# A change to a kernel

A Trainium2 kernel in raw Bass. Each change is traced through the code before it is run; then its result is given, and at the end why.

## The inputs

From the reference program:

~~~python
D_MODEL = 1024
BATCH = 1
SEQ = 1024
DEPTH = 1
HEAD_DIM = 64
Q_BLOCK = 128
EPS = 1e-6
A_HEADS = 8
A_W = A_HEADS * HEAD_DIM
B_HEADS = 8
B_W = B_HEADS * HEAD_DIM
B_Q_RANK = 256
B_KV_RANK = 128
IDX_HEADS = 8
IDX_DIM = 32
IDX_TOPK_MAX = 256
C_GROUPS = ((128, 1), (512, 4), (2048, 16))
C_HEADS_PER_GROUP = 4
C_HEADS = C_HEADS_PER_GROUP * len(C_GROUPS)
C_W = C_HEADS * HEAD_DIM
IN_WIDTHS = (A_W, A_W, A_W, A_HEADS, A_W,
             B_Q_RANK, B_KV_RANK, IDX_DIM, IDX_HEADS, B_W,
             C_W, C_W, C_W, C_W,
             D_MODEL, D_MODEL, D_MODEL)
D_IN = sum(IN_WIDTHS)
kernel_name = "hybrid_fox_dsa_dilated_gated"
F32 = jnp.float32
_drawn_inputs = setup_inputs
def setup_inputs(seed: int = 0) -> dict:
    key = jax.random.key(seed)
    ks = jax.random.split(key, 16)
    nrm = lambda k, shape, fan_in: jax.random.normal(k, shape, F32) * (fan_in ** -0.5)
    return {
        "x": jax.random.normal(ks[0], (BATCH, SEQ, D_MODEL), F32),
        "norm_g": 1.0 + 0.05 * jax.random.normal(ks[1], (DEPTH, D_MODEL), F32),
        "w_in": nrm(ks[2], (DEPTH, D_MODEL, D_IN), D_MODEL),
        "b_forget": 1.0 + 0.5 * jax.random.normal(ks[3], (DEPTH, A_HEADS), F32),
        "g_cq": 1.0 + 0.05 * jax.random.normal(ks[4], (DEPTH, B_Q_RANK), F32),
        "w_uq": nrm(ks[5], (DEPTH, B_Q_RANK, B_W), B_Q_RANK),
        "w_uq_idx": nrm(ks[6], (DEPTH, B_Q_RANK, IDX_HEADS * IDX_DIM), B_Q_RANK),
        "g_ckv": 1.0 + 0.05 * jax.random.normal(ks[7], (DEPTH, B_KV_RANK), F32),
        "w_ukv": nrm(ks[8], (DEPTH, B_KV_RANK, 2 * HEAD_DIM), B_KV_RANK),
        "w_a": nrm(ks[9], (DEPTH, A_W, D_MODEL), A_W),
        "w_b": nrm(ks[10], (DEPTH, B_W, D_MODEL), B_W),
        "w_c": nrm(ks[11], (DEPTH, C_W, D_MODEL), C_W),
        "w_o": nrm(ks[12], (DEPTH, D_MODEL, D_MODEL), D_MODEL),
        "final_g": 1.0 + 0.05 * jax.random.normal(ks[13], (D_MODEL,), F32),
    }
def setup_inputs(seed=0):
    import zlib
    import numpy as np
    out = dict(_drawn_inputs(seed))
    spreads = {}
    factors = {'g_ckv': 6.884}
    for name, (base, spread) in spreads.items():
        noise = np.random.default_rng([zlib.crc32(name.encode()), seed]).standard_normal(out[name].shape)
        drawn = base * np.exp(spread * noise) if base else spread * noise
        out[name] = __import__('jax').numpy.asarray(drawn.astype(out[name].dtype))
    for name, factor in factors.items():
        out[name] = (out[name] * factor).astype(out[name].dtype)
    return out
~~~

## The kernel

This version passes the check below. Parts that the changes do not touch are left out, as marked.

~~~python
from contextlib import ExitStack
import numpy as np
import concourse.bass as bass
from concourse import mybir
P = 128
D = 1024
T = 1024
KC = D // P
TB = T // P
HALF = 512
HD = 64
A_HEADS, B_HEADS, C_HEADS, IDX_HEADS = 8, 8, 12, 8
IDX_DIM = 32
TOPK = 256
ROUNDS = TOPK // 8
EPS = 1e-6
SCALE = HD ** -0.5
C_GROUPS = ((128, 1), (512, 4), (2048, 16))
NEG = -1e30
CAUSAL = -1e38
TAKEN = -3e38
SELECT_US = {"c": (0.8, 0.8), "c_merge": (0.6, 0.0), "a": (0.0, 2.4)}
WIDTHS = (("qa", 512), ("ka", 512), ("va", 512), ("fa", 8), ("za", 512), ("cq", 256), ("ckv", 128), ("kidx", 32),
# ... lines 24 to 28 left out
D_IN = at
F32, F32R, BF16 = mybir.dt.float32, mybir.dt.float32r, mybir.dt.bfloat16
ALU = mybir.AluOpType
ACTF = mybir.ActivationFunctionType
AX = mybir.AxisListType
RAW = 3
SPL = 3
PTS = 4
NCH = {"a": 4, "b": 4, "c": 6}
def c_slope(h):
    return float(np.float32(2.0 ** (-8.0 * (h + 1) / C_HEADS)))
def build_plan():
    plan, uses, blocks = [], [0] * 4, []
    count = {"ring": 0, "tp": 0, "hs": 0, "S": 0, "unit": 0, "stage": 0, "z": 0}
    tiles, unit_of_tp, units_seen, y_turn_of = {}, [], [], []
    def use(b):
        uses[b] += 1
        return b, uses[b] - 1
    def ring():
        count["ring"] += 1
        return use(2 + count["ring"] % 2)
    def nxt(name, n=1):
        count[name] += n
        return count[name] - n
    def step(kind, **kw):
        plan.append((kind, kw))
        return kw
    later, defer = [], [False]
    def flush_later():
        while later:
            later.pop(0)()
    def tile_pieces(kind, c, src, chunks=KC, **kw):
        u = [use(0), use(1)]
        tiles[kind, c] = u
        def read(th):
            name = kind[0] if kind[0] in "zgw" and len(kind) == 2 else kind
            if name == "z":
                step("z", c=c, u=u, th=th, zn=nxt("z"), **kw)
                if th:
                    for t in range(2):
                        step("z_split", c=c, th=t, zn=count["z"] - 2 + t, hs=nxt("hs"), br=kw["br"])
            else:
                step(name, c=c, u=u, th=th, **kw)
        for base in range(0, chunks, 4):
            nk = min(4, chunks - base)
            last = base + nk == chunks
            blocks.append(dict(kind=kind, nk=nk, c=c, base=base, last=last, done=u[1]))
            n = len(blocks) - 1
            for th in range(2):
                step("block", n=n, base=base, nk=nk, u=u[th], th=th, first=base == 0, last=last, src=src)
                if last:
                    later.append(lambda th=th: read(th))
                    if not defer[0]:
                        flush_later()
                yield
    def tile(*args, **kw):
        for _ in tile_pieces(*args, **kw):
            pass
    fill, owed = [], [0.0]
    def pump(pieces):
        owed[0] += pieces
        while owed[0] >= 1 and fill:
            owed[0] -= 1
            flush_later()
            try:
                next(fill[0])
            except StopIteration:
                fill.pop(0)
                owed[0] += 1
        if not fill:
            owed[0] = 0.0
    def flush():
        while fill:
            pump(1)
        flush_later()
# ... lines 104 to 135 left out
    def attend(br, after):
        units, before = [], {}
        for ch in range(NCH[br]):
            def v_turns(ch=ch):
                flush()
                for half in range(2):
                    tiles["V" + br, ch, half] = ring()
                    step("v_turn", br=br, ch=ch, half=half, use=tiles["V" + br, ch, half])
                fill.extend(qkv(br, ch + 1) if ch + 1 < NCH[br] else after())
            at = len(units)
            before.setdefault(at, []).append(v_turns)
            for hh in range(2):
                if br == "a":
                    def bcast(h=2 * ch + hh):
                        tiles["negc", h] = [ring(), ring()]
                        step("c_bcast", h=h, u=tiles["negc", h])
                    before.setdefault(max(0, len(units) - 1), []).append(bcast)
                for b in range(TB):
                    W = {0: P * min(b + 1, 2), 1: P * (b % 2 + 1), 2: P}[ch // 2] if br == "c" else P * (b + 1)
                    units.append(dict(br=br, ch=ch, hh=hh, b=b, W=W))
        softmax_run(units, before, 0.8)
        flush()
    def qkv(br, ch):
        return [tile_pieces(w + br, ch, "h") for w in "qkv"]
    def merge(br):
        n = NCH[br]
        for c in range(n):
            share = [ring(), ring()] if br == "c" else None
            if br == "c":
                step("share", c=c, u=share)
            yield from tile_pieces("z" + br, c, "h", br=br, share=share)
        for c in range(KC):
            yield from tile_pieces("g" + br, c, "h", br=br)
            yield from tile_pieces("w" + br, c, "y", chunks=n, br=br, gate=tiles["g" + br, c])
    step("phase", name="x")
    for th in range(2):
        for kc in range(KC):
            step("x_turn", kc=kc, th=th, use=use(kc % 4), hs=nxt("hs"))
    step("phase", name="small")
    tile("cq", 0, "h")
    tile("cq", 1, "h")
    tile("ckv", 2, "h")
    tile("small", 0, "h")
    fill.extend(qkv("c", 0))
    pump(1)
    for name, first, n in (("cq", 0, 2), ("ckv", 2, 1)):
        step("rms", name=name, first_chunk=first, n=n, u=[ring(), ring()], hs=nxt("hs", 2 * n))
        pump(1)
    step("forget")
    step("natural", u=[ring(), ring()])
    pump(1)
    step("phase", name="index")
    step("b_k", u=[ring(), ring()], hs=nxt("hs", 2))
    step("b_v", u=[ring()])
    for h in range(IDX_HEADS + 1):
        if h < IDX_HEADS:
            step("i_q", h=h, u=[ring(), ring()], hs=nxt("hs", 2))
            low_of_h = count["hs"]
        if h:
            for i in range(2, TB):
                step("i_dots", h=h - 1, i=i, S=nxt("S"), n=(h - 1) * 6 + i - 2, low=prev_low)
                if i == 4:
                    pump(1)
        prev_low = low_of_h
        if h < B_HEADS:
            step("b_q", h=h, u=[ring(), ring()], hs=nxt("hs", 2))
    step("phase", name="c")
    attend("c", lambda: qkv("a", 0))
    step("phase", name="c_stats")
    for g in range(3):
        for half in range(2):
            step("stat_turn", g=g, half=half, use=ring())
    step("stat_back", use=ring())
    for half in range(2):
        step("share_turn", half=half, use=ring())
    step("phase", name="c_merge")
    for _ in merge("c"):
        pass
    step("phase", name="a")
    attend("a", lambda: [])
    step("phase", name="b")
# ... lines 217 to 222 left out
    for _ in merge("b"):
# ... lines 224 to 227 left out
        for cc in range(KC):
# ... lines 229 to 231 left out
def hybrid_layer_kernel(nc, x, norm_g, w_in, b_forget, g_cq, w_uq, w_uq_idx, g_ckv, w_ukv, w_a, w_b, w_c, w_o, final_g,
                        out):
    plan, blocks, info = build_plan()
    tiles, units = info["tiles"], info["units"]
    with ExitStack() as ctx:
        def sb(name, shape, dt=F32, es=ctx):
            return es.enter_context(nc.sbuf_tensor(name, shape, dt))
        def psum(name, cols):
            return ctx.enter_context(nc.psum_tensor(name, [P, cols], F32))
        def sem(name):
            return ctx.enter_context(nc.semaphore(name))
        hs = sb("hs", [P, 2, KC, T], F32R)
# ... lines 244 to 264 left out
        def at(kib, name, shape, dt=F32):
            with ExitStack() as es:
                if kib:
                    sb(name + "_below", [P, int(kib * 256)], F32, es)
                return sb(name, shape, dt, es)
        xn, junk = at(0, "xn", [P, TB, D]), at(36, "junk", [P, D])
        cq_hl, ckv_hl = at(0, "cq_hl", [P, 2, 2, T], F32R), at(16, "ckv_hl", [P, 2, T], F32R)
        ix_hl = at(52, "ix_hl", [P, 2, 2, IDX_HEADS, 4, IDX_DIM], F32R)
        uq_hl = at(68, "uq_hl", [P, 2, 2, B_HEADS, 2, HD], F32R)
        ukv_hl, kidx_hl = at(84, "ukv_hl", [P, 2, 3, HD], F32R), at(36, "kidx_hl", [P, T], F32R)
        c_raw = [at(k, f"c_raw{n}", [P, T]) for n, k in enumerate((28, 32, 48))]
        c_tmp, small = at(40, "c_tmp", [P, 2, T]), at(86, "small", [P, T])
        uq_raw, ix_raw = at(90, "uq_raw", [P, 2, B_HEADS, HD]), at(94, "ix_raw", [P, 2, IDX_HEADS, IDX_DIM])
        ukv_raw, ones = at(96, "ukv_raw", [P, 2, HD]), at(96.5, "ones", [P, P])
        iq_st, bq_st, relu_t = at(40, "iq_st", [P, 2, T], F32R), at(32, "bq_st", [P, T], F32R), at(86, "relu_t", [P, 2, T])
        v_st = at(94, "v_st", [P, TB, HD])
        Y = {"c": at(0, "yc", [P, 6, T]), "a": at(0, "ya", [P, 4, T]), "b": at(64, "yb", [P, 4, T])}
        Q = {"c": [at(k, f"qc{k}", [P, T]) for k in (24, 36)], "a": [at(k, f"qa{k}", [P, T]) for k in (80, 16)]}
        K = {"c": [at(k, f"kc{k}", [P, T]) for k in (28, 40)], "a": [at(k, f"ka{k}", [P, T]) for k in (84, 20)]}
        V = {"c": [at(k, f"vc{k}", [P, TB, P]) for k in (32, 44)], "a": [at(k, f"va{k}", [P, TB, P]) for k in (88, 24)],
             "b": at(96, "vb", [P, TB, HD])}
        VT = {"c": at(48, "vtc", [P, T]), "a": at(92, "vta", [P, T])}
        PR = {"c": at(52, "pc", [P, 2, 2 * P]), "a": at(28, "pa", [P, 2, T]), "b": at(32, "pb", [P, 2, T])}
        PT = {"c": at(54, "ptc", [P, PTS, 4, P]), "a": at(36, "pta", [P, PTS, 4, P]), "b": at(40, "ptb", [P, PTS, 4, P])}
# ... lines 289 to 295 left out
        YH = {"c": at(0, "ych", [P, 6, T], F32R), "a": at(0, "yah", [P, 4, T], F32R), "b": at(64, "ybh", [P, 4, T], F32R)}
        YL = {"c": at(24, "ycl", [P, 6, T], F32R), "a": at(16, "yal", [P, 4, T], F32R), "b": at(0, "ybl", [P, 4, T], F32R)}
        tm = at(48, "tm", [P, 4, HALF])
        ms = at(56, "ms", [P, 2, T])
        mT = at(16, "mT", [P, KC, T])
# ... lines 301 to 304 left out
        bank = [psum(f"bank{i}", HALF) for i in range(4)]
# ... lines 306 to 308 left out
        qb_dram = nc.dram_tensor("qb_scratch", [B_HEADS, P, T], F32R, kind="Internal").ap()
        kb_dram = nc.dram_tensor("kb_scratch", [P, 2, T], F32R, kind="Internal").ap()
        vb_dram = nc.dram_tensor("vb_scratch", [P, TB, HD], F32, kind="Internal").ap()
        m_dram = nc.dram_tensor("merged_scratch", [KC, P, T], F32, kind="Internal").ap()
# ... lines 313 to 315 left out
        pw_in = sem("pw_in")
        raw_in = [sem(f"raw_in{i}") for i in range(RAW)]
        w_high, w_low, w_used = sem("w_high"), sem("w_low"), sem("w_used")
        bank_full = [sem(f"bank_full{i}") for i in range(4)]
        bank_free = [sem(f"bank_free{i}") for i in range(4)]
        s_full, s_free, logit_ready = sem("s_full"), sem("s_free"), sem("logit_ready")
        high_ready, low_ready = sem("high_ready"), sem("low_ready")
# ... lines 323 to 325 left out
        pw_high, pw_low = sem("pw_high"), sem("pw_low")
# ... lines 327 to 332 left out
        z_tanh, z_mul, mixed = sem("z_tanh"), sem("z_mul"), sem("mixed")
        kv_in, qb_in = sem("kv_in"), [sem(f"qb_in{i}") for i in range(2)]
        bias_b = sem("bias_b")
        m_high, m_low, o_full, o_free, res_ready = (sem(n) for n in ("m_high", "m_low", "o_full", "o_free", "res_ready"))
# ... lines 337 to 339 left out
        def full(eng, u):
            eng.wait_ge(bank_full[u[0]], u[1] + 1)
        def freed(eng, u):
            eng.wait_ge(bank_free[u[0]], u[1] + 1)
        def claim(pe, u):
            if u[1]:
                pe.wait_ge(bank_free[u[0]], u[1])
        def phase_end(eng, name, k):
            eng.drain().then_inc(ended[name], 1)
            if name != "pe":
                for other in ended:
                    if other != name:
                        eng.wait_ge(ended[other], k)
        def block_done(eng, n):
            if blocks[n]["last"]:
                full(eng, blocks[n]["done"])
            else:
                eng.wait_ge(w_used, sum(not b["last"] for b in blocks[:n + 1]))
# ... lines 358 to 361 left out
            def cols(w, col, width=P):
                return w[rows, col:col + width].rearrange("(k p) c -> p k c", p=P)
# ... lines 364 to 374 left out
        def v_tokens(br, ch, t, b):
            g = ch // 2 if br == "c" else 0
            if g == 1:
                return t.rearrange("q (x r) -> q r x", r=4)[:, b // 2, (b % 2) * P:(b % 2 + 1) * P]
            return t[:, b * P:(b + 1) * P]
        def score_of(i):
            o = P * i * (i + 1) // 2
            return score[:, o:o + P * (i + 1)]
        def logit_bias(u):
            if u["br"] == "a":
                return negc[:, u["hh"], 0:u["W"]]
            if u["br"] == "b":
                return score_of(u["b"])
            return bmc[:, u["hh"], 0:P] if u["ch"] // 2 == 2 else bmc[:, u["hh"], 2 * P - u["W"]:2 * P]
        def stats_of(u):
            if u["br"] == "c":
                h4 = 2 * (u["ch"] % 2) + u["hh"]
                return stat[:, u["ch"] // 2, u["b"], 0, h4:h4 + 1], stat[:, u["ch"] // 2, u["b"], 1, h4:h4 + 1]
            k = u["unit"] % 8
            return nmax[:, k:k + 1], den[:, k:k + 1]
        steps = {}
        for kind, a in plan:
            steps.setdefault(kind, []).append(a)
        last_low = {"w" + br: max(z["hs"] for z in steps["z_split"] if z["br"] == br) + 1 for br in "cab"}
        split_of = {(z["br"], z["c"], z["th"]): z["hs"] for z in steps["z_split"]}
        mix_base = {"a": 0, "b": 2 * KC}
        b_low = max(r["hs"] for r in steps["rms"]) + 2
        last_S, last_pv, last_unit = {}, {}, {}
        for u in units:
            last_S[u["br"], u["ch"]] = u["S"]
# ... lines 405 to 409 left out
        def turned_room(eng, grp):
            if grp["tp"] >= PTS:
                full(eng, info["unit_of_tp"][grp["tp"] - PTS]["pv"])
        def stage_room(eng, u):
            if u["b"] % 4 == 0 and u["stage"] >= 2:
                full(eng, info["y_turns"][u["stage"] - 2])
# ... lines 416 to 444 left out
        def _(pool):
            g = nc.gpsimd
            chain = [0]
            def then(ins):
                chain[0] += 1
                ins.then_inc(pool_consts, 1)
                pool.wait_ge(pool_consts, chain[0])
# ... lines 452 to 471 left out
            for kind, a in plan:
# ... lines 473 to 504 left out
                elif kind == "b_v":
                    freed(pool, a["u"][0])
                    pool.dma_start(vb_dram, v_st[:]).then_inc(kv_spilled, 16)
                elif kind == "b_q":
                    pool.wait_ge(low_ready, a["hs"] + 2)
                    pool.dma_start(qb_dram[a["h"]], bq_st[:]).then_inc(spilled, 16)
                elif kind == "logits" and a["br"] == "b" and a["b"] == 0:
                    for h in ([0, 1] if a["h"] == 0 else [a["h"] + 1] if a["h"] + 1 < B_HEADS else []):
# ... lines 513 to 529 left out
        def _(pe):
            def split_product(out_, wh, wl, mh, ml, start, stop):
                pe.matmul(out_, wh, mh, start=start, stop=False)
                pe.matmul(out_, wh, ml, start=False, stop=False)
                return pe.matmul(out_, wl, mh, start=False, stop=stop)
            k = 0
            for kind, a in plan:
# ... lines 537 to 549 left out
                elif kind == "block":
# ... lines 551 to 566 left out
                    if a["last"]:
                        ins.then_inc(bank_full[th], 1)
                    elif th == 1:
                        ins.then_inc(w_used, 1)
                elif kind == "rms":
                    pe.wait_ge(rms_sq, 1 if a["name"] == "cq" else 2)
                    pe.wait_ge(ones_ready, 1)
                    for th, u in enumerate(a["u"]):
# ... lines 575 to 580 left out
                    for u in tiles["small", 0]:
# ... lines 582 to 596 left out
                elif kind == "b_v":
                    u = a["u"][0]
                    claim(pe, u)
                    for b in range(TB):
                        tk = slice(b * P, (b + 1) * P)
                        ins = split_product(bank[u[0]][:, b * HD:(b + 1) * HD], ckv_hl[:, 0, tk], ckv_hl[:, 1, tk],
                                            ukv_hl[:, 0, 2, :], ukv_hl[:, 1, 2, :], True, True)
                    ins.then_inc(bank_full[u[0]], 1)
                elif kind in ("b_q", "i_q"):
                    w = (uq_hl if kind == "b_q" else ix_hl)
                    for th, u in enumerate(a["u"]):
                        claim(pe, u)
                        ts = slice(th * HALF, (th + 1) * HALF)
                        for c in range(2):
                            ins = split_product(bank[u[0]][:], w[:, 0, c, a["h"]], w[:, 1, c, a["h"]],
                                                cq_hl[:, 0, c, ts], cq_hl[:, 1, c, ts], c == 0, c == 1)
                        ins.then_inc(bank_full[u[0]], 1)
                elif kind == "i_dots":
                    if a["i"] == 2:
                        pe.wait_ge(low_ready, a["low"])
# ... lines 617 to 619 left out
                    W = (a["i"] + 1) * P
# ... lines 621 to 769 left out
        def _(act):
            A = nc.scalar.activation
            chain = [0]
            done = [0]
            def then(ins):
                chain[0] += 1
                ins.then_inc(act_chain, 1)
                act.wait_ge(act_chain, chain[0])
            def split_high(upto):
                while done[0] < min(upto, len(blocks)):
                    n = done[0]
                    b = blocks[n]
                    done[0] += 1
                    act.wait_ge(raw_in[n % RAW], loads[n][1])
                    if b["kind"] == "wo":
                        dst = wo_hl[b["half"]][:, 0, b["c"], :]
                        src = w_raw[:, n % RAW].rearrange("p k c -> p (k c)")
                    else:
                        if n >= SPL:
                            block_done(act, n - SPL)
                        dst, src = w_hl[:, n % SPL, 0, 0:b["nk"], :], w_raw[:, n % RAW, 0:b["nk"], :]
                    A(dst, src, ACTF.Copy).then_inc(w_high, 1)
            k = 0
            for kind, a in plan:
                if kind == "phase":
# ... lines 795 to 803 left out
                            act.wait_ge(var_ready, th + 1)
                            hb = slice(4 * th, 4 * th + 4)
                            A(rstd[:, 1, hb], rstd[:, 0, hb], ACTF.Sqrt).then_inc(sd_ready, 1)
                    if a["name"] == "small":
                        act.wait_ge(pw_in, 48)
                        for r in range(2):
                            A(uq_hl[:, 0, :, :, r, :], uq_raw[:], ACTF.Copy)
                        for r in range(4):
                            ins = A(ix_hl[:, 0, :, :, r, :], ix_raw[:], ACTF.Copy)
                        for r, s in ((0, 0), (1, 0), (2, 1)):
                            ins = A(ukv_hl[:, 0, r, :], ukv_raw[:, s, :], ACTF.Copy)
                        ins.then_inc(pw_high, 1)
                elif kind == "x_turn":
                    full(act, a["use"])
                    A(hs[:, 0, a["kc"], a["th"] * HALF:(a["th"] + 1) * HALF], bank[a["use"][0]][:], ACTF.Copy,
# ... lines 819 to 822 left out
                elif kind in ("cq", "ckv", "small"):
                    th = a["th"]
                    full(act, a["u"][th])
                    dst = small[:] if kind == "small" else c_raw[a["c"]][:]
                    A(dst[:, th * HALF:(th + 1) * HALF], bank[th][:], ACTF.Copy).then_inc(bank_free[th], 1)
                elif kind == "rms":
                    for c in range(a["n"]):
                        ch = a["first_chunk"] + c
                        for u in tiles["cq" if ch < 2 else "ckv", ch]:
# ... lines 832 to 838 left out
                        act.wait_ge(rms_var, kk + 1)
                        v = c_tmp[:, 0, th * HALF:(th + 1) * HALF]
                        A(v, v, ACTF.Sqrt).then_inc(rms_sd, 1)
                    for c in range(a["n"]):
                        ch = a["first_chunk"] + c
                        act.wait_ge(rms_y, ch + 1)
                        dst = ckv_hl[:, 0, :] if ch == 2 else cq_hl[:, 0, ch, :]
# ... lines 846 to 851 left out
                    for u in tiles["small", 0]:
# ... lines 853 to 867 left out
                    A(v_st[:].rearrange("p b d -> p (b d)"), bank[u[0]][:], ACTF.Copy).then_inc(bank_free[u[0]], 1)
                elif kind in ("b_q", "i_q"):
                    h = a["h"]
                    if kind == "b_q":
                        if h:
                            act.wait_ge(spilled, 16 * h)
                        dst, scale = bq_st[:], SCALE * 2.0 ** (h + 1)
                    else:
                        if h < 2:
                            act.wait_ge(kv_spilled, 32)
                        else:
                            act.wait_ge(s_full, 6 * (h - 1))
                        dst, scale = iq_st[:, h % 2, :], 1.0
                    for th, u in enumerate(a["u"]):
                        full(act, u)
                        A(dst[:, th * HALF:(th + 1) * HALF], bank[u[0]][:], ACTF.Copy, scale=scale).then_inc(high_ready, 1)
                elif kind == "i_dots":
                    act.wait_ge(s_full, a["S"] + 1)
                    if a["n"] >= 2:
                        act.wait_ge(relu_used, a["n"] - 1)
                    W = (a["i"] + 1) * P
# ... lines 889 to 932 left out
                      scale=-1.0, accum_out=dn).then_inc(s_free, 1)
                elif kind == "turn":
                    for grp in a["groups"]:
                        if grp["tp"] % 2:
                            full(act, grp["use"])
                            turned_room(act, grp)
                            b = grp["use"][0]
# ... lines 940 to 995 left out
                elif kind == "g":
# ... lines 997 to 1002 left out
                    else:
                        act.wait_ge(mixed, mix_base[br] + 2 * (c - 2) + th + 1)
                    A(tm[:, 2 * (c % 2) + th, :], bank[th][:], ACTF.Tanh, scale=0.5).then_inc(bank_free[th], 1)
                elif kind == "final":
                    for cc in range(KC):
                        A(hs[:, 0, cc, :], mT[:, cc, :], ACTF.Copy, scale=0.25).then_inc(m_high, 1)
                        split_high(a["first"] + cc + 1)
                    act.wait_ge(m_low, KC)
                    split_high(a["first"] + 2 * KC)
                    for b in range(TB):
# ... lines 1013 to 1017 left out
        def _(dve):
# ... lines 1019 to 1021 left out
            def then(ins):
                chain[0] += 1
                ins.then_inc(dve_chain, 1)
                dve.wait_ge(dve_chain, chain[0])
            def split_low(upto):
                while done[0] < min(upto, len(blocks)):
                    n = done[0]
                    b = blocks[n]
                    done[0] += 1
                    dve.wait_ge(w_high, n + 1)
                    if b["kind"] == "wo":
                        hi, lo = wo_hl[b["half"]][:, 0, b["c"], :], wo_hl[b["half"]][:, 1, b["c"], :]
                        src = w_raw[:, n % RAW].rearrange("p k c -> p (k c)")
                    else:
                        hi, lo = w_hl[:, n % SPL, 0, 0:b["nk"], :], w_hl[:, n % SPL, 1, 0:b["nk"], :]
                        src = w_raw[:, n % RAW, 0:b["nk"], :]
                    v.tensor_tensor(lo, src, hi.bitcast(F32), ALU.subtract).then_inc(w_low, 1)
            rounds = [(i, r) for i in range(2, TB) for r in range(ROUNDS)]
            credit, at_round = [0.0], [0]
            def select(us):
                credit[0] += us
                while at_round[0] < len(rounds):
                    i, r = rounds[at_round[0]]
                    cost = 2 * P * (i + 1) / 960 + 0.2
                    if credit[0] < cost:
                        return
                    credit[0] -= cost
                    at_round[0] += 1
                    if r == 0:
                        dve.wait_ge(pool_causal, i - 1)
                    then(v.max(top8[:], score_of(i)))
                    then(v.match_replace(score_of(i), top8[:], score_of(i), TAKEN))
                    if r == ROUNDS - 1:
                        then(v.tensor_scalar(score_of(i), score_of(i), 0.66 * TAKEN, NEG, ALU.is_ge, ALU.mult))
                        dve.wait_ge(pool_srow, 1)
                        then(v.scalar_tensor_tensor(score_of(i), score_of(i), float(-P * i), srow[:, 0:P * (i + 1)],
                                                    ALU.add, ALU.add))
            def low_of(dst, src, hi):
                v.tensor_tensor(dst, src, hi.bitcast(F32), ALU.subtract).then_inc(low_ready, 1)
            rate = (0.0, 0.0)
            k = 0
            for kind, a in plan:
                if kind == "phase":
# ... lines 1065 to 1069 left out
                    if a["name"] == "x":
                        v.memset(ones[:], 1.0).then_inc(ones_ready, 1)
                        for th in range(2):
# ... lines 1073 to 1077 left out
                            for i in range(4 * th, 4 * th + 4):
                                v.tensor_scalar(xn[:, i, :], xn[:, i, :], rstd[:, 2, i:i + 1], None,
                                                ALU.mult).then_inc(xs_ready, 1)
                        dve.wait_ge(consts_in, 64)
                    if a["name"] == "small":
                        dve.wait_ge(pw_high, 1)
                        for r in range(2):
                            ins = v.tensor_tensor(uq_hl[:, 1, :, :, r, :], uq_raw[:], uq_hl[:, 0, :, :, r, :].bitcast(F32),
                                                  ALU.subtract)
                        ins.then_inc(pw_low, 1)
                        for r in range(4):
                            ins = v.tensor_tensor(ix_hl[:, 1, :, :, r, :], ix_raw[:], ix_hl[:, 0, :, :, r, :].bitcast(F32),
                                                  ALU.subtract)
                        ins.then_inc(pw_low, 1)
                        for r, s in ((0, 0), (1, 0), (2, 1)):
                            ins = v.tensor_tensor(ukv_hl[:, 1, r, :], ukv_raw[:, s, :], ukv_hl[:, 0, r, :].bitcast(F32),
                                                  ALU.subtract)
                        ins.then_inc(pw_low, 1)
                    rate = SELECT_US.get(a["name"], (0.0, 0.0))
                    if a["name"] == "a":
                        dve.wait_ge(pool_consts, 2)
# ... lines 1099 to 1112 left out
                    if a["th"] == 0:
                        split_low(min(a["n"] + SPL, info["first_wo"]))
                    select(rate[0])
                elif kind == "rms":
                    width = P * a["n"]
                    for th, u in enumerate(a["u"]):
                        full(dve, u)
# ... lines 1120 to 1124 left out
                    for th, u in enumerate(a["u"]):
                        dve.wait_ge(rms_var, n0 + th + 1)
                        dve.sem_inc(bank_free[u[0]], 1)
                    for c in range(a["n"]):
                        ch = a["first_chunk"] + c
                        v.scalar_tensor_tensor(c_raw[ch][:], c_raw[ch][:], gq[:, ch:ch + 1], c_tmp[:, 0, :], ALU.mult,
                                               ALU.mult).then_inc(rms_y, 1)
# ... lines 1132 to 1162 left out
                elif kind in ("b_q", "i_q"):
                    q_t = bq_st[:] if kind == "b_q" else iq_st[:, a["h"] % 2, :]
                    spans = ((64, 128),) if kind == "b_q" else ((32, 64), (96, 128))
                    scale = SCALE * 2.0 ** (a["h"] + 1) if kind == "b_q" else 1.0
                    for th, u in enumerate(a["u"]):
                        ts = slice(th * HALF, (th + 1) * HALF)
                        dve.wait_ge(high_ready, a["hs"] + th + 1)
                        for p0, p1 in spans:
                            ins = v.scalar_tensor_tensor(q_t[p0:p1, ts], bank[u[0]][p0:p1, :], scale,
                                                         q_t[p0:p1, ts].bitcast(F32), ALU.mult, ALU.subtract)
                        ins.then_inc(low_ready, 1)
                    for th, u in enumerate(a["u"]):
                        dve.wait_ge(low_ready, a["hs"] + th + 1)
                        dve.sem_inc(bank_free[u[0]], 1)
                elif kind == "i_dots":
                    W, i = (a["i"] + 1) * P, a["i"]
                    dve.wait_ge(s_free, a["S"] + 1)
# ... lines 1180 to 1199 left out
                                           stats_of(a)[0]).then_inc(logit_ready, 1)
                elif kind == "turn":
                    for grp in a["groups"]:
                        if grp["tp"] % 2 == 0:
                            full(dve, grp["use"])
                            turned_room(dve, grp)
                            b = grp["use"][0]
                            v.tensor_copy(PT[a["br"]][:, grp["tp"] % PTS, 0:grp["nc"], :].rearrange("p c q -> p (c q)"),
                                          bank[b][:, 0:grp["nc"] * P]).then_inc(bank_free[b], 1)
# ... lines 1209 to 1256 left out
                elif kind == "w":
# ... lines 1258 to 1266 left out
                    else:
                        v.scalar_tensor_tensor(gate, gate, 1.0, bank[th][:], ALU.add, ALU.mult).then_inc(bank_free[th], 1)
                        freed(dve, a["u"][th])
                        dve.wait_ge(m_loaded[c % 2], 16 * ((KC // 2 if br == "b" else 0) + c // 2 + 1))
                        v.tensor_tensor(mT[:, c, ts] if br == "b" else so_far, so_far, gate, ALU.add).then_inc(mixed, 1)
                elif kind == "final":
                    for cc in range(KC):
                        dve.wait_ge(m_high, cc + 1)
                        v.scalar_tensor_tensor(hs[:, 1, cc, :], mT[:, cc, :], 0.25, hs[:, 0, cc, :].bitcast(F32), ALU.mult,
                                               ALU.subtract).then_inc(m_low, 1)
                        split_low(a["first"] + cc + 1)
                    split_low(a["first"] + 2 * KC)
                    dve.wait_ge(xo_in, 16 * TB)
# ... lines 1280 to 1293 left out
_INS = ["x", "norm_g", "w_in", "b_forget", "g_cq", "w_uq", "w_uq_idx", "g_ckv", "w_ukv", "w_a", "w_b", "w_c", "w_o",
        "final_g"]
_OUTS = [((1, T, D), "float32")]
def kernel(**inputs):
# ... lines 1298 to 1303 left out
    for name in _INS:
        a = _np.ascontiguousarray(inputs[name])
        arrays[f"in_{name}_dram"] = a
        args.append(nc.dram_tensor(f"in_{name}_dram", a.shape, _mybir.dt.from_np(a.dtype), kind="ExternalInput").ap())
    for i, (shape, dtype) in enumerate(_OUTS):
        dt = _mybir.dt.from_np(_np.dtype(dtype))
        args.append(nc.dram_tensor(f"out_{i}_dram", shape, dt, kind="ExternalOutput").ap())
# ... lines 1311 to 1314 left out
~~~

## The check

Each version is built for the chip and then run in the instruction-level simulator with its race detector on. The run must end, and the outputs must be finite and agree with the reference within bounds. A version can fail by a data race, a semaphore race, a deadlock, NaN or inf, wrong values, a read of memory that it has not written, or a refusal by the build. The simulator fills memory that was never written with NaN and refuses most reads of bytes that still belong to an earlier tile. The race detector takes semaphore waits and drains, with what follows from them, as order. Queue order serves between TensorE's matmuls and transposes, except in the row-tile case below; on another engine it does not order a compute instruction's write after an earlier compute instruction's read, whatever the distance. It also counts as data races, when nothing orders them, two engines on one PSUM bank and 32-partition quadrant, reads included; two matmuls from different row tiles of one tiling mode into one bank and quadrant; and two Pool instructions in which different Q7 cores both read or both write the same 16 partitions, the cores being counted from each operand's start partition. A wait on an engine's compute instruction covers its earlier compute instructions. Most reads of SBUF or PSUM bytes last written under another tensor's name are refused, padding included.

## Change 1, to the kernel above

~~~diff
--- before.py
+++ after.py
@@ -160,13 +160,22 @@
     def merge(br):
         n = NCH[br]
         for c in range(n):
-            share = [ring(), ring()] if br == "c" else None
-            if br == "c":
-                step("share", c=c, u=share)
-            yield from tile_pieces("z" + br, c, "h", br=br, share=share)
+            share = []
+            pieces = tile_pieces("z" + br, c, "h", br=br, share=share)
+            for k, _ in enumerate(pieces):
+                if k == 1 and br == "c":
+                    share.extend([ring(), ring()])
+                    yield
+                    step("share", c=c, u=share)
+                else:
+                    yield
+        yield from tile_pieces("g" + br, 0, "h", br=br)
         for c in range(KC):
-            yield from tile_pieces("g" + br, c, "h", br=br)
+            if c + 1 < KC:
+                yield from tile_pieces("g" + br, c + 1, "h", br=br)
             yield from tile_pieces("w" + br, c, "y", chunks=n, br=br, gate=tiles["g" + br, c])
+            if br == "b" and c == KC - 2:
+                step("m_split", chunks=range(KC - 2))
     step("phase", name="x")
     for th in range(2):
         for kc in range(KC):
@@ -174,43 +183,44 @@
     step("phase", name="small")
     tile("cq", 0, "h")
     tile("cq", 1, "h")
-    tile("ckv", 2, "h")
-    tile("small", 0, "h")
-    fill.extend(qkv("c", 0))
-    pump(1)
+    fill.extend([tile_pieces("ckv", 2, "h"), tile_pieces("small", 0, "h")] + qkv("c", 0))
     for name, first, n in (("cq", 0, 2), ("ckv", 2, 1)):
-        step("rms", name=name, first_chunk=first, n=n, u=[ring(), ring()], hs=nxt("hs", 2 * n))
-        pump(1)
+        step("rms_sum", name=name, first_chunk=first, n=n, u=[ring(), ring()])
+        pump(4)
+        step("rms_norm", name=name, first_chunk=first, n=n, hs=nxt("hs", 2 * n))
     step("forget")
     step("natural", u=[ring(), ring()])
-    pump(1)
+    pump(4)
     step("phase", name="index")
     step("b_k", u=[ring(), ring()], hs=nxt("hs", 2))
     step("b_v", u=[ring()])
+    low = {}
     for h in range(IDX_HEADS + 1):
-        if h < IDX_HEADS:
-            step("i_q", h=h, u=[ring(), ring()], hs=nxt("hs", 2))
-            low_of_h = count["hs"]
-        if h:
-            for i in range(2, TB):
-                step("i_dots", h=h - 1, i=i, S=nxt("S"), n=(h - 1) * 6 + i - 2, low=prev_low)
-                if i == 4:
-                    pump(1)
-        prev_low = low_of_h
-        if h < B_HEADS:
-            step("b_q", h=h, u=[ring(), ring()], hs=nxt("hs", 2))
+        def project(kind, th):
+            if h < IDX_HEADS:
+                step(kind, h=h, th=th, u=ring(), hs=nxt("hs"))
+                if kind == "i_q":
+                    low[h] = count["hs"]
+        beside = [lambda: project("i_q", 0), lambda: project("i_q", 1), lambda: pump(1), lambda: project("b_q", 0),
+                  lambda: project("b_q", 1), lambda: None]
+        for i, other in zip(range(2, TB), beside):
+            if h:
+                step("i_dots", h=h - 1, i=i, S=nxt("S"), n=(h - 1) * 6 + i - 2, low=low[h - 1])
+            other()
     step("phase", name="c")
     attend("c", lambda: qkv("a", 0))
     step("phase", name="c_stats")
     for g in range(3):
         for half in range(2):
             step("stat_turn", g=g, half=half, use=ring())
+    fill.append(merge("c"))
+    pump(1)
     step("stat_back", use=ring())
+    pump(1)
     for half in range(2):
         step("share_turn", half=half, use=ring())
     step("phase", name="c_merge")
-    for _ in merge("c"):
-        pass
+    flush()
     step("phase", name="a")
     attend("a", lambda: [])
     step("phase", name="b")
@@ -398,7 +408,7 @@
         last_low = {"w" + br: max(z["hs"] for z in steps["z_split"] if z["br"] == br) + 1 for br in "cab"}
         split_of = {(z["br"], z["c"], z["th"]): z["hs"] for z in steps["z_split"]}
         mix_base = {"a": 0, "b": 2 * KC}
-        b_low = max(r["hs"] for r in steps["rms"]) + 2
+        b_low = max(r["hs"] for r in steps["rms_norm"]) + 2
         last_S, last_pv, last_unit = {}, {}, {}
         for u in units:
             last_S[u["br"], u["ch"]] = u["S"]
@@ -505,8 +515,8 @@
                 elif kind == "b_v":
                     freed(pool, a["u"][0])
                     pool.dma_start(vb_dram, v_st[:]).then_inc(kv_spilled, 16)
-                elif kind == "b_q":
-                    pool.wait_ge(low_ready, a["hs"] + 2)
+                elif kind == "b_q" and a["th"]:
+                    pool.wait_ge(low_ready, a["hs"] + 1)
                     pool.dma_start(qb_dram[a["h"]], bq_st[:]).then_inc(spilled, 16)
                 elif kind == "logits" and a["br"] == "b" and a["b"] == 0:
                     for h in ([0, 1] if a["h"] == 0 else [a["h"] + 1] if a["h"] + 1 < B_HEADS else []):
@@ -568,7 +578,7 @@
                         ins.then_inc(bank_full[th], 1)
                     elif th == 1:
                         ins.then_inc(w_used, 1)
-                elif kind == "rms":
+                elif kind == "rms_sum":
                     pe.wait_ge(rms_sq, 1 if a["name"] == "cq" else 2)
                     pe.wait_ge(ones_ready, 1)
                     for th, u in enumerate(a["u"]):
@@ -603,14 +613,13 @@
                                             ukv_hl[:, 0, 2, :], ukv_hl[:, 1, 2, :], True, True)
                     ins.then_inc(bank_full[u[0]], 1)
                 elif kind in ("b_q", "i_q"):
-                    w = (uq_hl if kind == "b_q" else ix_hl)
-                    for th, u in enumerate(a["u"]):
-                        claim(pe, u)
-                        ts = slice(th * HALF, (th + 1) * HALF)
-                        for c in range(2):
-                            ins = split_product(bank[u[0]][:], w[:, 0, c, a["h"]], w[:, 1, c, a["h"]],
-                                                cq_hl[:, 0, c, ts], cq_hl[:, 1, c, ts], c == 0, c == 1)
-                        ins.then_inc(bank_full[u[0]], 1)
+                    w, u, th = (uq_hl if kind == "b_q" else ix_hl), a["u"], a["th"]
+                    claim(pe, u)
+                    ts = slice(th * HALF, (th + 1) * HALF)
+                    for c in range(2):
+                        ins = split_product(bank[u[0]][:], w[:, 0, c, a["h"]], w[:, 1, c, a["h"]],
+                                            cq_hl[:, 0, c, ts], cq_hl[:, 1, c, ts], c == 0, c == 1)
+                    ins.then_inc(bank_full[u[0]], 1)
                 elif kind == "i_dots":
                     if a["i"] == 2:
                         pe.wait_ge(low_ready, a["low"])
@@ -804,15 +813,7 @@
                             act.wait_ge(var_ready, th + 1)
                             hb = slice(4 * th, 4 * th + 4)
                             A(rstd[:, 1, hb], rstd[:, 0, hb], ACTF.Sqrt).then_inc(sd_ready, 1)
-                    if a["name"] == "small":
-                        act.wait_ge(pw_in, 48)
-                        for r in range(2):
-                            A(uq_hl[:, 0, :, :, r, :], uq_raw[:], ACTF.Copy)
-                        for r in range(4):
-                            ins = A(ix_hl[:, 0, :, :, r, :], ix_raw[:], ACTF.Copy)
-                        for r, s in ((0, 0), (1, 0), (2, 1)):
-                            ins = A(ukv_hl[:, 0, r, :], ukv_raw[:, s, :], ACTF.Copy)
-                        ins.then_inc(pw_high, 1)
+                        split_high(SPL)
                 elif kind == "x_turn":
                     full(act, a["use"])
                     A(hs[:, 0, a["kc"], a["th"] * HALF:(a["th"] + 1) * HALF], bank[a["use"][0]][:], ACTF.Copy,
@@ -825,7 +826,7 @@
                     full(act, a["u"][th])
                     dst = small[:] if kind == "small" else c_raw[a["c"]][:]
                     A(dst[:, th * HALF:(th + 1) * HALF], bank[th][:], ACTF.Copy).then_inc(bank_free[th], 1)
-                elif kind == "rms":
+                elif kind == "rms_sum":
                     for c in range(a["n"]):
                         ch = a["first_chunk"] + c
                         for u in tiles["cq" if ch < 2 else "ckv", ch]:
@@ -839,6 +840,16 @@
                         act.wait_ge(rms_var, kk + 1)
                         v = c_tmp[:, 0, th * HALF:(th + 1) * HALF]
                         A(v, v, ACTF.Sqrt).then_inc(rms_sd, 1)
+                    if a["name"] == "cq":
+                        act.wait_ge(pw_in, 48)
+                        for r in range(2):
+                            A(uq_hl[:, 0, :, :, r, :], uq_raw[:], ACTF.Copy)
+                        for r in range(4):
+                            ins = A(ix_hl[:, 0, :, :, r, :], ix_raw[:], ACTF.Copy)
+                        for r, s in ((0, 0), (1, 0), (2, 1)):
+                            ins = A(ukv_hl[:, 0, r, :], ukv_raw[:, s, :], ACTF.Copy)
+                        ins.then_inc(pw_high, 1)
+                elif kind == "rms_norm":
                     for c in range(a["n"]):
                         ch = a["first_chunk"] + c
                         act.wait_ge(rms_y, ch + 1)
@@ -868,8 +879,9 @@
                     A(v_st[:].rearrange("p b d -> p (b d)"), bank[u[0]][:], ACTF.Copy).then_inc(bank_free[u[0]], 1)
                 elif kind in ("b_q", "i_q"):
                     h = a["h"]
+                    th, u = a["th"], a["u"]
                     if kind == "b_q":
-                        if h:
+                        if h and th == 0:
                             act.wait_ge(spilled, 16 * h)
                         dst, scale = bq_st[:], SCALE * 2.0 ** (h + 1)
                     else:
@@ -878,9 +890,8 @@
                         else:
                             act.wait_ge(s_full, 6 * (h - 1))
                         dst, scale = iq_st[:, h % 2, :], 1.0
-                    for th, u in enumerate(a["u"]):
-                        full(act, u)
-                        A(dst[:, th * HALF:(th + 1) * HALF], bank[u[0]][:], ACTF.Copy, scale=scale).then_inc(high_ready, 1)
+                    full(act, u)
+                    A(dst[:, th * HALF:(th + 1) * HALF], bank[u[0]][:], ACTF.Copy, scale=scale).then_inc(high_ready, 1)
                 elif kind == "i_dots":
                     act.wait_ge(s_full, a["S"] + 1)
                     if a["n"] >= 2:
@@ -933,7 +944,7 @@
                       scale=-1.0, accum_out=dn).then_inc(s_free, 1)
                 elif kind == "turn":
                     for grp in a["groups"]:
-                        if grp["tp"] % 2:
+                        if grp["tp"] % 2 or a["br"] == "a":
                             full(act, grp["use"])
                             turned_room(act, grp)
                             b = grp["use"][0]
@@ -1003,9 +1014,16 @@
                     else:
                         act.wait_ge(mixed, mix_base[br] + 2 * (c - 2) + th + 1)
                     A(tm[:, 2 * (c % 2) + th, :], bank[th][:], ACTF.Tanh, scale=0.5).then_inc(bank_free[th], 1)
+                elif kind == "m_split":
+                    for u in tiles["gb", KC - 1]:
+                        full(act, u)
+                    for cc in a["chunks"]:
+                        act.wait_ge(mixed, mix_base["b"] + 2 * cc + 2)
+                        A(hs[:, 0, cc, :], mT[:, cc, :], ACTF.Copy, scale=0.25).then_inc(m_high, 1)
                 elif kind == "final":
                     for cc in range(KC):
-                        A(hs[:, 0, cc, :], mT[:, cc, :], ACTF.Copy, scale=0.25).then_inc(m_high, 1)
+                        if cc >= KC - 2:
+                            A(hs[:, 0, cc, :], mT[:, cc, :], ACTF.Copy, scale=0.25).then_inc(m_high, 1)
                         split_high(a["first"] + cc + 1)
                     act.wait_ge(m_low, KC)
                     split_high(a["first"] + 2 * KC)
@@ -1058,6 +1076,10 @@
                                                     ALU.add, ALU.add))
             def low_of(dst, src, hi):
                 v.tensor_tensor(dst, src, hi.bitcast(F32), ALU.subtract).then_inc(low_ready, 1)
+            def m_split_low(cc):
+                dve.wait_ge(m_high, cc + 1)
+                v.scalar_tensor_tensor(hs[:, 1, cc, :], mT[:, cc, :], 0.25, hs[:, 0, cc, :].bitcast(F32), ALU.mult,
+                                       ALU.subtract).then_inc(m_low, 1)
             rate = (0.0, 0.0)
             k = 0
             for kind, a in plan:
@@ -1079,20 +1101,6 @@
                                 v.tensor_scalar(xn[:, i, :], xn[:, i, :], rstd[:, 2, i:i + 1], None,
                                                 ALU.mult).then_inc(xs_ready, 1)
                         dve.wait_ge(consts_in, 64)
-                    if a["name"] == "small":
-                        dve.wait_ge(pw_high, 1)
-                        for r in range(2):
-                            ins = v.tensor_tensor(uq_hl[:, 1, :, :, r, :], uq_raw[:], uq_hl[:, 0, :, :, r, :].bitcast(F32),
-                                                  ALU.subtract)
-                        ins.then_inc(pw_low, 1)
-                        for r in range(4):
-                            ins = v.tensor_tensor(ix_hl[:, 1, :, :, r, :], ix_raw[:], ix_hl[:, 0, :, :, r, :].bitcast(F32),
-                                                  ALU.subtract)
-                        ins.then_inc(pw_low, 1)
-                        for r, s in ((0, 0), (1, 0), (2, 1)):
-                            ins = v.tensor_tensor(ukv_hl[:, 1, r, :], ukv_raw[:, s, :], ukv_hl[:, 0, r, :].bitcast(F32),
-                                                  ALU.subtract)
-                        ins.then_inc(pw_low, 1)
                     rate = SELECT_US.get(a["name"], (0.0, 0.0))
                     if a["name"] == "a":
                         dve.wait_ge(pool_consts, 2)
@@ -1113,7 +1121,7 @@
                     if a["th"] == 0:
                         split_low(min(a["n"] + SPL, info["first_wo"]))
                     select(rate[0])
-                elif kind == "rms":
+                elif kind == "rms_sum":
                     width = P * a["n"]
                     for th, u in enumerate(a["u"]):
                         full(dve, u)
@@ -1125,6 +1133,21 @@
                     for th, u in enumerate(a["u"]):
                         dve.wait_ge(rms_var, n0 + th + 1)
                         dve.sem_inc(bank_free[u[0]], 1)
+                    if a["name"] == "cq":
+                        dve.wait_ge(pw_high, 1)
+                        for r in range(2):
+                            ins = v.tensor_tensor(uq_hl[:, 1, :, :, r, :], uq_raw[:], uq_hl[:, 0, :, :, r, :].bitcast(F32),
+                                                  ALU.subtract)
+                        ins.then_inc(pw_low, 1)
+                        for r in range(4):
+                            ins = v.tensor_tensor(ix_hl[:, 1, :, :, r, :], ix_raw[:], ix_hl[:, 0, :, :, r, :].bitcast(F32),
+                                                  ALU.subtract)
+                        ins.then_inc(pw_low, 1)
+                        for r, s in ((0, 0), (1, 0), (2, 1)):
+                            ins = v.tensor_tensor(ukv_hl[:, 1, r, :], ukv_raw[:, s, :], ukv_hl[:, 0, r, :].bitcast(F32),
+                                                  ALU.subtract)
+                        ins.then_inc(pw_low, 1)
+                elif kind == "rms_norm":
                     for c in range(a["n"]):
                         ch = a["first_chunk"] + c
                         v.scalar_tensor_tensor(c_raw[ch][:], c_raw[ch][:], gq[:, ch:ch + 1], c_tmp[:, 0, :], ALU.mult,
@@ -1164,16 +1187,15 @@
                     q_t = bq_st[:] if kind == "b_q" else iq_st[:, a["h"] % 2, :]
                     spans = ((64, 128),) if kind == "b_q" else ((32, 64), (96, 128))
                     scale = SCALE * 2.0 ** (a["h"] + 1) if kind == "b_q" else 1.0
-                    for th, u in enumerate(a["u"]):
-                        ts = slice(th * HALF, (th + 1) * HALF)
-                        dve.wait_ge(high_ready, a["hs"] + th + 1)
-                        for p0, p1 in spans:
-                            ins = v.scalar_tensor_tensor(q_t[p0:p1, ts], bank[u[0]][p0:p1, :], scale,
-                                                         q_t[p0:p1, ts].bitcast(F32), ALU.mult, ALU.subtract)
-                        ins.then_inc(low_ready, 1)
-                    for th, u in enumerate(a["u"]):
-                        dve.wait_ge(low_ready, a["hs"] + th + 1)
-                        dve.sem_inc(bank_free[u[0]], 1)
+                    th, u = a["th"], a["u"]
+                    ts = slice(th * HALF, (th + 1) * HALF)
+                    dve.wait_ge(high_ready, a["hs"] + 1)
+                    for p0, p1 in spans:
+                        ins = v.scalar_tensor_tensor(q_t[p0:p1, ts], bank[u[0]][p0:p1, :], scale,
+                                                     q_t[p0:p1, ts].bitcast(F32), ALU.mult, ALU.subtract)
+                    ins.then_inc(low_ready, 1)
+                    dve.wait_ge(low_ready, a["hs"] + 1)
+                    dve.sem_inc(bank_free[u[0]], 1)
                 elif kind == "i_dots":
                     W, i = (a["i"] + 1) * P, a["i"]
                     dve.wait_ge(s_free, a["S"] + 1)
@@ -1200,7 +1222,7 @@
                                            stats_of(a)[0]).then_inc(logit_ready, 1)
                 elif kind == "turn":
                     for grp in a["groups"]:
-                        if grp["tp"] % 2 == 0:
+                        if grp["tp"] % 2 == 0 and a["br"] != "a":
                             full(dve, grp["use"])
                             turned_room(dve, grp)
                             b = grp["use"][0]
@@ -1269,11 +1291,13 @@
                         freed(dve, a["u"][th])
                         dve.wait_ge(m_loaded[c % 2], 16 * ((KC // 2 if br == "b" else 0) + c // 2 + 1))
                         v.tensor_tensor(mT[:, c, ts] if br == "b" else so_far, so_far, gate, ALU.add).then_inc(mixed, 1)
+                elif kind == "m_split":
+                    for cc in a["chunks"]:
+                        m_split_low(cc)
                 elif kind == "final":
                     for cc in range(KC):
-                        dve.wait_ge(m_high, cc + 1)
-                        v.scalar_tensor_tensor(hs[:, 1, cc, :], mT[:, cc, :], 0.25, hs[:, 0, cc, :].bitcast(F32), ALU.mult,
-                                               ALU.subtract).then_inc(m_low, 1)
+                        if cc >= KC - 2:
+                            m_split_low(cc)
                         split_low(a["first"] + cc + 1)
                     split_low(a["first"] + 2 * KC)
                     dve.wait_ge(xo_in, 16 * TB)
~~~

### Trace

1. Hunks in order.
- `merge`: `share` becomes a list filled at k == 1. A `yield` now stands between its `ring()` calls and `step("share")`. Tile g runs one chunk ahead, and `m_split` is added for b.
- Plan, small: ckv and small tiles go through `fill`. `rms` becomes `rms_sum` and `rms_norm`, with `pump(4)` between.
- Index: `i_q` and `b_q` are split by `th` and placed between `i_dots`.
- c_stats: `fill.append(merge("c"))` with a `pump(1)` before and after `stat_back`. The rest is flushed in c_merge.
- `b_low` is renamed to read `rms_norm`. Pool's `b_q` spill fires on `th` 1 only.
- PE, ACT, DVE: the `rms_sum` rename, and the per-half `b_q`/`i_q` code.
- The pw splits move into `rms_sum` of cq (`uq_hl`, `ix_hl`, `ukv_hl`; `pw_high`, `pw_low`). ACT gets `split_high(SPL)` in phase x.
- Branch a turns all go to ACT. `m_split` is added on ACT and DVE (`hs`, `mT`, `m_high`, `m_low`).

2. Small phase, piece counts. A tile with 8 chunks yields four pieces (bases 0 and 4, two halves). After `rms_sum` of cq, `pump(4)` runs all four ckv pieces, and both ckv reads are emitted with the last block of each half. After `rms_sum` of ckv the first `next` ends ckv and is credited back, and four small pieces follow. So `tiles["ckv", 2]` exists at the second `rms_sum` and `tiles["small", 0]` at `forget`. The third `pump(4)` runs Q of c, written at 24 to 28 KiB. `cq_hl` and `ckv_hl` end at 24 and `c_raw0` starts at 28, so these do not overlap. The aliases in the left-out lines cannot be checked.

3. Index phase, fill. There are nine `pump(1)` calls, h = 0 to 8, against eight remaining pieces (K and V). K lands at 28 to 32, where `c_raw0` is dead after `rms_norm` and a phase end. VT lands at 48 to 52, beside `iq_st` at 40 to 48 and `ix_hl` from 52. `bq_st` is at 32 to 36. No overlap with live data is visible.

4. Does the split `i_q`/`b_q` keep its semaphore numbers? For h = 0: i_q th 0 takes hs n and th 1 takes n+1, so `low[0]` = n+2. b_q takes n+2 and n+3. DVE waits `high_ready` at hs+1, increments `low_ready`, then waits hs+1 before freeing the bank. Pool waits hs+1 of th 1, the same value as the former hs+2 of the pair. `iq_st` reuse at h = 2 waits `s_full` ≥ 6, all dots of head 0, and those six steps precede it on PE. At h = 8 `project` does nothing and `low[7]` is set. `bq_st` at th 0 waits `spilled` 16·h, and th 1 follows on ACT under that same wait. This closes.

5. pw splits. `pw_high` is raised by ACT in `rms_sum` of cq after its Sqrt steps, and DVE waits for it only after its own `rms_var` waits, so ACT's Sqrt does not depend on the DVE work behind it. The first matmul that reads `uq_hl` comes in the index phase, later in the plan.

6. `merge("c")` called from c_stats. What does `pump(1)` leave unfinished? `attend("c")` ends with `flush()`, so `fill` is empty and `owed` is 0. The first `pump(1)` after the stat_turns emits block base 0, th 0 (k = 0) and yields. Then `step("stat_back", use=ring())`. The second `pump(1)` emits block base 0, th 1 (k = 1), runs `share.extend([ring(), ring()])`, and stops at the `yield`. `step("share", ...)` is not yet emitted. Next the plan takes two `share_turn` steps with `use=ring()` each. Then comes phase c_merge, and only in `flush()` does the generator resume and emit `share`.

7. Number the ring. Let `share` receive (X, n) and (Y, m), X and Y being banks 2 and 3 in some order. `ring()` alternates, so `share_turn` half 0 gets (X, n+1) and half 1 gets (Y, m+1). The plan has share_turn (X, n+1) first and share (X, n) later. PE, ACT, DVE and Pool each walk `plan` in order.

8. Who can advance? `claim` is `pe.wait_ge(bank_free[u[0]], u[1])`, so for (X, n+1) it needs `bank_free[X]` ≥ n+1, with use n already released. Use n is released only after the `share` step's matmul, which PE issues behind this wait. PE therefore stands at share_turn half 0. The PE body of `share_turn` is left out, so the claim there is not seen. Without it, the reader's `full` needs `bank_full[X]` ≥ n+2, while only uses 0 to n-1 and this one have counted, giving n+1. The missing one again comes from `share`, behind phase c_merge. PE does not wait at a phase end, but `share` broadcasts what `share_turn` produces, so its operand would have to wait for the stuck reader. Both protocols that the printed helpers allow stop.

9. Could something else have been emitted to break this? `pump` emits exactly one piece for one owed, and `flush_later` has nothing pending at base 0. In the former text, `share` took its rings and was stepped at once, so use order and plan order agreed. In the new text they disagree only for c = 0, since later chunks run inside one flush where nothing comes between the yield and the step.

10. g one ahead. In branches a and b, from c = 1 on, Tanh of g(c+1) waits `mixed` ≥ base + 2(c-1) + th + 1, supplied by w(c-1), which is earlier in the plan. `tm` slots alternate by c % 2, so no cycle arises.

11. `m_split`. ACT overwrites `hs[:, 0, cc]` only after `full` of gb 7, whose tile reads `hs` last, and after `mixed` ≥ 16 + 2cc + 2 (28 for cc = 5), supplied by w 5. DVE waits `m_high` cc+1, and final continues with cc = 6, 7, so the counts meet 8. This closes.

12. Branch a turns. ACT takes every group and DVE none, and each group keeps one reader and one `bank_free` increment.

13. Weighing. One fault is found: rings for `share` of chunk 0 are taken before those of `share_turn` but used after them, which makes a wait that can never be met, on every schedule. Nothing earlier in the plan shows a race. The left-out bodies of `share_turn` and `share` keep a little doubt. The forecast is a deadlock at the end of c_stats.

Verdict before the run: it deadlocks (chance of passing: 4 in 100).

### Result

The version deadlocked.

~~~text
DeadlockException: Deadlock detected!
simulate(): machine quiescent with 15 timeline(s) still parked — deadlock:
  Core 0: PE waits for ACT, ACT waits for PE.
  Core 0: PE is stuck at I-3928 (Matmult, kernel.py:744): bank_free3 (Sem123) is 142 and must be >= 143. ACT I-11840 (Activation, kernel.py:995) would add 1, but ACT is stuck at it; 194 more instructions would add to it.
  Core 0: ACT is stuck at I-11840 (Activation, kernel.py:995): bank_full3 (Sem119) is 142 and must be >= 144. PE I-3931 (Matmult, kernel.py:744) would add 1, but comes 3 instructions after I-3928, where PE is stuck; 194 more instructions would add to it.
  Core 0: DVE is stuck at I-15033 (EventSemaphore, just before kernel.py:1056): ended_pe (Sem175) is 4 and must be >= 5. PE I-3938 (Drain, just before kernel.py:753) would add 1, but comes 9 instructions after I-3928, where PE is stuck; 4 more ins
~~~

## Trying a fix

Steps 7 and 8 found this fault: X is bank 3. PE's claim needs `bank_free3` 143 and has 142; ACT's `full` needs `bank_full3` 144 and has 142. Use 142, taken for `share`, lies behind `share_turn`'s use 143. The `share` rings must be taken after the `yield`.

~~~diff
--- before.py
+++ after.py
@@ -165,6 +165,6 @@
             for k, _ in enumerate(pieces):
                 if k == 1 and br == "c":
+                    yield
                     share.extend([ring(), ring()])
-                    yield
                     step("share", c=c, u=share)
                 else:
~~~

For chunk 0 the generator now stops before taking rings, so both `share_turn` uses get the earlier numbers and `share` takes its own directly before its step. The list is filled before the k == 2 block, hence before any z read. For later chunks nothing comes between the two lines, so their order is unchanged. The split small and index phases already ran; a hidden fault in c_merge, branch a or `m_split` remains the main risk. Chance of passing: 88 in 100.

The patched version passed the check.

The run confirms that taking the `share` rings after the `yield` ends the deadlock and that no further fault appears in c_merge, branch a, branch b or `m_split`; the patched version was not run on a chip. The patch cures the fault. It adds no wait and gives up nothing of the change: chunk 0's first two z blocks still run in c_stats, and `share` was already stepped in c_merge.

## Why change 1 failed

The rule is the code's: `use` numbers a bank's uses when they are taken, `claim` and `full` count them, and PE, ACT, DVE and Pool each walk `plan` in order. So for each bank the order of taking must be the order of stepping. Before the change, `share = [ring(), ring()]` and `step("share", c=c, u=share)` stood with no `yield` between them, and `merge` ran only after the `share_turn` steps. The Trainium skill's page "Debugging Trainium Hangs" lists unsatisfiable semaphore waits as a cause of hangs, so a chip would hang too (not run).

The trace in hindsight. The forecast before the run of change 1 was right, and steps 6 to 8 decided it. Step 8 did not see the `share_turn` body and tried both protocols. The result settles this: PE does claim there and parks in it, and ACT is the reader. That `share` consumes what `share_turn` produces was a guess, and was not needed. Steps 3 and 12 also rested partly on left-out lines. The patched version keeps the arrangements of steps 2 to 5 and 10 to 12, and it passed.

To carry over. When a plan-building generator is made interruptible, check that no `yield` falls between taking a numbered bank use and emitting the step that consumes it, wherever a step with a later use of the same bank can be emitted in between.
